# A change to a kernel

A Trainium2 kernel in raw Bass. Each change is traced through the code before it is run; then its result is given, and at the end why.

## The inputs

From the reference program:

~~~python
D_MODEL = 1024
BATCH = 1
SEQ = 1024
DEPTH = 2
GRID_W = 64
CTX_LEN = 256
N_EVEN = (DEPTH + 1) // 2
N_ODD = DEPTH // 2
N_MOD = 6
EPS = 1e-6
POOL_WINDOWS = (2, 4, 8, 16)
N_POOL = 4
POOL_GROUP = 3 * D_MODEL // 16
POOL_WIDTH = N_POOL * POOL_GROUP
FOURIER_WIDTH = D_MODEL // 4
AB_WIDTH = POOL_WIDTH + FOURIER_WIDTH
HEAD_DIM = 64
N_Q_HEADS = D_MODEL // 128
N_KV_HEADS = N_Q_HEADS // 4
GQA_GROUP = N_Q_HEADS // N_KV_HEADS
WINDOW = 128
BLOCK = 128
ROPE_THETA = 10000.0
RWKV_HEADS = D_MODEL // 128
RWKV_WIDTH = RWKV_HEADS * HEAD_DIM
DECAY_LORA = 64
AAA_LORA = 64
GATE_LORA = 128
GN_EPS = 64e-5
ATT_WIDTH = N_Q_HEADS * HEAD_DIM
KV_WIDTH = N_KV_HEADS * HEAD_DIM
CD_SIZES = (ATT_WIDTH, KV_WIDTH, KV_WIDTH, 3 * RWKV_WIDTH, DECAY_LORA, AAA_LORA, GATE_LORA)
CD_WIDTH = 2560
CD_OUT = ATT_WIDTH + RWKV_WIDTH
D_FF = 2816
kernel_name = 'hybrid_pool_fourier_swa_rwkv7_dit'
~~~

The reference program's inputs, by name, type and shape:

~~~text
x: float32 [1, 1024, 1024]
c: float32 [1, 1024]
ctx: float32 [1, 256, 1024]
c_ctx: float32 [1024]
ada_w: float32 [2, 1024, 6144]
ada_b: float32 [2, 6144]
norm1: float32 [2, 1024]
norm2: float32 [2, 1024]
ffn_up: float32 [2, 1024, 5632]
ffn_conv: float32 [2, 3, 5632]
ffn_down: float32 [2, 2816, 1024]
ab_w_in: float32 [1, 1024, 1024]
pool_w: float32 [1, 4, 192, 192]
pool_scale: float32 [1, 768]
fourier_w: float32 [1, 256, 256]
ab_w_out: float32 [1, 1024, 1024]
cd_w_in: float32 [1, 1024, 2560]
q_norm: float32 [1, 64]
k_norm: float32 [1, 64]
attn_sink: float32 [1, 8]
rwkv_conv: float32 [1, 3, 1536]
rwkv_w0: float32 [1, 2, 512]
rwkv_w2: float32 [1, 2, 64, 512]
rwkv_a0: float32 [1, 2, 512]
rwkv_a2: float32 [1, 2, 64, 512]
rwkv_k_k: float32 [1, 512]
rwkv_k_a: float32 [1, 512]
rwkv_r_k: float32 [1, 8, 64]
rwkv_lnx_w: float32 [1, 512]
rwkv_lnx_b: float32 [1, 512]
rwkv_g_up: float32 [1, 128, 512]
cd_w_out: float32 [1, 1024, 1024]
~~~

## The kernel

This version passes the check below. Parts that the changes do not touch are left out, as marked.

~~~python
import numpy as np
import concourse.bass as bass
from concourse import mybir
ALU = mybir.AluOpType
ACT = mybir.ActivationFunctionType
AX = mybir.AxisListType
F32 = mybir.dt.float32
F32R = mybir.dt.float32r
P = 128
D = 1024
KT = D // P
SEQ = 1024
CTX = 256
# ... lines 14 to 26 left out
class Chain:
    def __init__(self, eng, sem, base=0):
        self.eng, self.sem, self.n, self.base = eng, sem, 0, base
    def link(self, ins):
        ins.then_inc(self.sem, 1)
        self.n += 1
        self.eng.wait_ge(self.sem, self.n + self.base)
class Kernel:
    def __init__(self, nc, a, out):
# ... lines 36 to 38 left out
        self.sems = []
# ... lines 40 to 65 left out
        self.ps = nc.psum_tensor("ps", [P, 2, 4, 512], F32).__enter__()
    def place(self, name, shape, dt, at=None):
# ... lines 68 to 72 left out
    def sem(self, name):
        sem = self.nc.alloc_semaphore(name)
        self.sems.append(sem)
        return sem
    def phase_over(self):
        self.nc.clear_and_free_semaphores(self.sems)
        self.nc.all_engine_barrier(sem_only=True)
        self.sems = []
# ... lines 81 to 92 left out
class Weights:
# ... lines 94 to 107 left out
    def divide_one(self, pool, raw, slot, nth, turn, to=None):
        K = self.K
        hi, lo = to or (K.whi[:, slot, :], K.wlo[:, slot, :])
        pool.wait_ge(self.loaded[raw], 16 * (turn + 1))
# ... lines 112 to 116 left out
    mm = None
    w = slice(sub * P, (sub + 1) * P)
    for n, (wt, x) in enumerate([(K.whi, xhi), (K.whi, xlo), (K.wlo, xhi)]):
        for c, (at, width) in enumerate(cols):
# ... lines 121 to 132 left out
        mm = pe.matmul(bank[32 * j:32 * j + 32, :], K.cond[:, k, :], piece[:, i * 512:(i + 1) * 512],
                       start=k == 0, stop=k == KT - 1)
# ... lines 135 to 137 left out
        mm = pe.transpose(bank[:, b * P:(b + 1) * P], row[:, b * P:(b + 1) * P], K.eye[:, :])
# ... lines 139 to 146 left out
def gains_of(dve, K, n, conds=(0, 1)):
    part = 1 if n % 2 == 0 else 4
    g = K.S("norm").rearrange("p (n k) -> p n k", n=4)
    for c in conds:
        ins = dve.scalar_tensor_tensor(K.gs[:, n, :, c], K.mod[:, n // 2, part * KT:(part + 1) * KT, c],
                                       1.0, g[:, n, :], ALU.add, ALU.mult)
    return ins
class NormStream:
    CHUNKS = [(0, 512, 0), (512, 512, 0), (1024, 256, 1)]
# ... lines 156 to 168 left out
    def bank(self, c):
        return self.K.ps[:, c % 2, 3, :]
# ... lines 171 to 176 left out
        return sum(1 for i in range(8 * c + k) if i % 8 in self.POOL_KS)
    def by_dve(self, c, k):
        return 8 * c + k - self.pooled(c, k)
    def act_square(self, act, m):
# ... lines 181 to 183 left out
        to = self.acc[:, :] if m == 0 else self.sq[:, m % 2, :]
        act.activation(to, K.h[:, m, :], ACT.Square).then_inc(self.squared, 1)
# ... lines 186 to 190 left out
    def pe_sums(self, pe, c):
        at, w, _ = self.CHUNKS[c]
        pe.wait_ge(self.acc_done, KT - 1)
        if c >= 2:
            pe.wait_ge(self.scaled, 8 * (c - 1))
# ... lines 196 to 200 left out
        at, w, _ = self.CHUNKS[c]
# ... lines 202 to 205 left out
        at, w, _ = self.CHUNKS[c]
# ... lines 207 to 210 left out
        at, w, _ = self.CHUNKS[c]
# ... lines 212 to 217 left out
    def dve_scale(self, dve, c, k):
        at, w, _ = self.CHUNKS[c]
# ... lines 220 to 227 left out
        dve.scalar_tensor_tensor(self.t[:, i % self.RING, 0:w], self.K.h[:, k, at:at + w], self.gain(c, k),
                                 self.bank(c)[:, 0:w], ALU.mult, ALU.mult).then_inc(self.scaled, 1)
    def act_hi(self, act, c, k):
        at, w, _ = self.CHUNKS[c]
        i = 8 * c + k
        act.wait_ge(self.scaled, i + 1)
# ... lines 234 to 244 left out
        at, w, _ = self.CHUNKS[c]
# ... lines 246 to 250 left out
        at, w, _ = self.CHUNKS[c]
# ... lines 252 to 263 left out
        mm = pe.matmul(K.ps[:, slot, c, 0:width], wt[:, s, w], x[:, k, at:at + width],
                       start=start and n == 0, stop=stop and n == 2)
    return mm
class TokenNorm(NormStream):
# ... lines 268 to 280 left out
    def act_square(self, act, c, m):
        at, w, _ = self.CHUNKS[c]
# ... lines 283 to 289 left out
        to = self.accs[c % 2][:, 0:w] if m == 0 else self.sq[:, m % 2, 0:w]
        act.activation(to, self.K.h[:, m, at:at + w], ACT.Square).then_inc(self.squared, 1)
# ... lines 292 to 298 left out
    def pe_sums(self, pe, c):
        w = self.CHUNKS[c][1]
        pe.wait_ge(self.acc_done, (KT - 1) * (c + 1))
        if c >= 2:
            pe.wait_ge(self.scaled, KT * (c - 1))
# ... lines 304 to 319 left out
def start_phase(K):
# ... lines 321 to 325 left out
    row = K.place("ada_row0", [P, 512], F32, at=K.s_at + 28672)
# ... lines 327 to 351 left out
    with nc.Block() as block:
# ... lines 353 to 402 left out
        def _(act):
# ... lines 404 to 414 left out
            act.copy(row[:, :], K.ps[:, 0, 0, :]).then_inc(row_out, 1)
# ... lines 416 to 421 left out
            def evict(m):
                act.wait_ge(done, m + 1)
                z = bank_cols(K, m % 2)
                if m < 6:
                    act.copy(K.za[:, m, ZA_AT[0]:ZA_AT[0] + SEQ], z[:, 0:SEQ])
                    act.copy(K.za[:, m, ZA_AT[1]:ZA_AT[1] + CTX], z[:, SEQ:NT]).then_inc(stored, 1)
                else:
                    act.copy(K.zb[:, m - 6, :], z).then_inc(stored, 1)
            act.wait_ge(zeroed, 3)
            for m in range(KT):
                if m == 2:
                    for half in range(2):
                        act.wait_ge(g_done, half + 1)
                        act.copy(K.dft_g[:, half, :], K.ps[:, 1, 3, :]).then_inc(g_out, 1)
                evict(m)
                if m == 3:
                    act.wait_ge(piece_used, 16)
                    act.copy(row2[:, :], K.ps[:, 0, 3, :]).then_inc(row_out, 1)
                if m == 6:
                    act.wait_ge(piece_used, 32)
                    act.copy(row2[:, :], K.ps[:, 0, 3, :]).then_inc(row_out, 1)
# ... lines 443 to 561 left out
def add_gated(dve, K, layer, part, m, slot, segs):
    for c, (at, n) in enumerate(segs):
        ins = dve.scalar_tensor_tensor(K.h[:, m, at:at + n], bank_cols(K, slot)[:, at:at + n],
                                       K.part(layer, part, m, c), K.h[:, m, at:at + n], ALU.mult, ALU.add)
    return ins
class OutProduct:
# ... lines 568 to 573 left out
        self.chunks = self.norm.CHUNKS[0:n_chunks]
# ... lines 575 to 588 left out
        at = SEQ + (k % 2) * P
# ... lines 590 to 617 left out
    def round_y(self, act, c, k):
        at, w, _ = self.chunks[c]
# ... lines 620 to 622 left out
        act.copy(self.K.uhi[:, k, x], self.y[k][:, x]).then_inc(self.y_hi, 1)
    def split_y(self, dve, c, k):
        K = self.K
        at, w, _ = self.chunks[c]
# ... lines 627 to 631 left out
        at, w, _ = self.chunks[c]
# ... lines 633 to 656 left out
        for c, (at, w, cond) in enumerate(self.chunks):
# ... lines 658 to 694 left out
    for at, n in segs:
# ... lines 696 to 702 left out
class InProduct:
# ... lines 704 to 741 left out
        for c, (at, w) in enumerate(COLS[:2]):
# ... lines 743 to 764 left out
    def act(self, act):
# ... lines 766 to 778 left out
        for m in range(ZT + 1):
# ... lines 780 to 792 left out
            elif m == 18:
                act.activation(st[0:64, m % 3, :], z[0:64, :], ACT.Tanh)
                act.copy(st[64:128, m % 3, :], z[64:128, :]).then_inc(self.ready, 1)
            elif m == 19:
                act.activation(o, z, ACT.Sigmoid).then_inc(self.ready, 1)
            else:
                act.copy(o, z).then_inc(self.ready, 1)
# ... lines 800 to 841 left out
        at = 96 + (4 * e + r if r < 4 else 32 + 8 * e + 2 * (r - 4))
# ... lines 843 to 861 left out
def ffn_phase(K, tag, dram, layer, cols, segs, y_dram=None, out=None):
# ... lines 863 to 878 left out
    chunks = norm.CHUNKS[0:len(cols)]
# ... lines 880 to 883 left out
        at = tap0 + t * 44 + (q % 2) * FT + q // 2 + 2 * g
# ... lines 885 to 905 left out
    with nc.Block() as block:
        @block.sync
        def _(sp):
            proj.load(sp)
            W.load(sp)
            if out is not None:
# ... lines 912 to 915 left out
                sp.wait_ge(stored, 16 * KT * len(chunks))
# ... lines 917 to 920 left out
        def _(pool):
            all_ks = [(c, k) for c in range(len(cols)) for k in norm.POOL_KS]
            def up(g, par):
# ... lines 924 to 929 left out
                for q in range(4):
# ... lines 931 to 938 left out
                    turn = (2 * g if is_early(g) else 3 * g - 1) + q // 2
# ... lines 940 to 1068 left out
        def _(dve):
# ... lines 1070 to 1092 left out
            def down(g, par):
                for m in range(KT):
                    dve.wait_ge(down_done, 8 * g + m + 1)
                    if m == 1:
                        h = K.h[:, m, 0:SEQ].rearrange("p (b c) -> p b c", b=2)
                        ins = dve.scalar_tensor_tensor(h, K.ps[:, :, 3, :], K.part(layer, 5, m, 0), h, ALU.mult, ALU.add)
                        if ctx:
                            h = K.h[:, m, SEQ:NT]
                            ins = dve.scalar_tensor_tensor(h, K.ps[:, 1, 2, 0:CTX], K.part(layer, 5, m, 1), h, ALU.mult,
                                                           ALU.add)
                        ins.then_inc(added, 1)
# ... lines 1104 to 1124 left out
def pool_fourier_phase(K):
    nc, a = K.nc, K.a
    za, zb = K.za, K.zb
    HALF = SEQ // 2
# ... lines 1129 to 1145 left out
    yb_done, dve_own, ya_done, y_out, y_hi, y_split = [
        K.sem(f"mix_{x}") for x in ("yb", "dve_own", "ya", "y_out", "y_hi", "y_split")]
    outs = [(0, [0, 1]), (1, [0, 1, 2]), (2, [1, 2])]
    order = [6, 7] + list(range(6))
    with nc.Block() as block:
# ... lines 1151 to 1171 left out
        def _(pe):
# ... lines 1173 to 1216 left out
            for half in range(2):
                for o, ins in outs:
                    m = 3 * half + o
                    pe.wait_ge(y_out, max(2, m + 1))
# ... lines 1221 to 1228 left out
        def _(act):
            for t in range(NPQ):
                act.wait_ge(pq_done, t + 1)
                n = 256 if t == FT4 else 512
                act.copy(PQ[:, t, 0:n], K.ps[:, 1, t % 3, 0:n]).then_inc(pq_out, 1)
            for n, m in enumerate(order):
# ... lines 1235 to 1240 left out
                if m >= 6:
                    act.copy(even[:, m - 6, :], K.ps[:, 0, 2 * (m - 6), :])
                    act.copy(yt[:, HALF:HALF + 1], K.ps[:, 1, m - 6, CTX:CTX + 1])
                    act.copy(yt[:, SEQ:NT], K.ps[:, 1, m - 6, 0:CTX]).then_inc(y_out, 1)
                else:
                    act.activation(yt[:, :], bank_cols(K, m % 2), ACT.Identity,
                                   scale=K.S("pool_scale")[:, m:m + 1]).then_inc(y_out, 1)
        @block.vector
        def _(dve):
            for s, op in enumerate((ALU.add, ALU.subtract)):
                dve.tensor_tensor(fold[:, s, :, 1:HALF], zb[:, :, 1:HALF], zb[:, :, SEQ - 1:HALF:-1], op).then_inc(folded, 1)
# ... lines 1252 to 1254 left out
            for n, m in enumerate(order):
                dve.wait_ge(y_out, n + 1)
# ... lines 1257 to 1264 left out
def attention_phase(K):
# ... lines 1266 to 1269 left out
    at = [K.u_at]
# ... lines 1271 to 1275 left out
    X = buf("x", [P, NT + 2 * SEQ])
# ... lines 1277 to 1311 left out
    S = lambda n: K.sem("att_" + n)
# ... lines 1313 to 1325 left out
    CHUNKS = [(2, 0, 512), (2, SEQ, CTX), (0, 0, 512), (1, 0, 512), (2, 512, 512), (0, 512, 512), (1, 512, 512)]
# ... lines 1327 to 1330 left out
    bank = lambda n: K.ps[:, n // 4, n % 4, :]
# ... lines 1332 to 1341 left out
    def tiles(b):
        return keys(b) + [8, 9]
# ... lines 1344 to 1376 left out
    with nc.Block() as block:
# ... lines 1378 to 1406 left out
        def _(pool):
# ... lines 1408 to 1419 left out
            def low_of(c, blocks):
# ... lines 1421 to 1425 left out
                for hh in range(1 if c in (3, Q10B) else 2):
                    pool.wait_ge(q_hi, 2 * q_seq(c) + hh + 1)
                    src, dst = slice(64 * hh, 64 * hh + 64), slice(64 - 64 * hh, 128 - 64 * hh)
# ... lines 1429 to 1461 left out
        def _(pe):
# ... lines 1463 to 1477 left out
            def turn(c):
# ... lines 1479 to 1628 left out
        def _(act):
# ... lines 1630 to 1643 left out
            def high(c):
# ... lines 1645 to 1650 left out
                if x == 2:
                    act.copy(khi[:, g, col:col + w], X[:, r]).then_inc(k_hi, 1)
# ... lines 1653 to 1655 left out
                for hh in range(2):
                    q = slice(64 * hh, 64 * hh + 64)
                    act.copy(qs[q, 2 * x + hh, col:col + w], X[q, r]).then_inc(q_hi, 1)
# ... lines 1659 to 1675 left out
            def p_copy(b, j):
# ... lines 1677 to 1682 left out
                act.copy(pT[:, t % RING, :, :].rearrange("p h c -> p (h c)"), pt_ps(t)).then_inc(p_act, 1)
            def spread_out(b):
# ... lines 1685 to 1687 left out
                act.copy(rs[:, :], rs_ps).then_inc(rs_done, 1)
# ... lines 1689 to 1734 left out
        def _(dve):
# ... lines 1736 to 1752 left out
            def low_of(c):
# ... lines 1754 to 1760 left out
                for hh in ((1,) if c in (3, Q10B) else (0, 1)):
                    dve.wait_ge(q_hi, 2 * q_seq(c) + hh + 1)
                    src, dst = slice(64 * hh, 64 * hh + 64), slice(64 - 64 * hh, 128 - 64 * hh)
# ... lines 1764 to 1774 left out
            def maximum(b, h):
                g, i, s, n = b // NB, b % NB, b % 2, 4 * b + h
                dve.wait_ge(scored, n + 1)
                dve.reduce_max(mx[:, s, h:h + 1], s_ps(n)[:, 0:P * len(tiles(b))], AX.X).then_inc(maxed, 1)
# ... lines 1779 to 1849 left out
CL = 64
# ... lines 1851 to 1855 left out
TILES = PAIRS * TOK
RGROUPS = TILES // 2
LV = 5
NS = 3
GAP = 5
STAGES = 5 + 2 * LV
GN_EPS = 64e-5
class Rwkv:
    def __init__(self, K):
        self.K = K
        self.at, self.low = K.u_at, K.w_at
        keep, low = self.keep, self.low_keep
        self.AZ = K.place("rw_az", [P, NS, 4, P], F32, at=K.ring_at)
        self.PX = K.place("rw_px", [P, NS, 4, CL], F32, at=K.ring_at + 6144)
        self.M = K.place("rw_m", [P, NS, 4, CL], F32, at=K.ring_at + 12288)
        self.TS = low("ts", [P, NS, 22, CL])
        self.XT = low("xt", [P, NS, 4, CL])
        self.X = low("x", [P, NS, 2, P])
        self.TW = low("tw", [P, NS, 4, P])
        self.XT0 = keep("xt0", [P, NS, 4, CL])
        self.ar = keep("ar", [P, 3, 2, 2, 2, P])
# ... lines 1877 to 1880 left out
        self.HP = keep("HP", [P, 2, NC, CL])
# ... lines 1882 to 1886 left out
        self.S = keep("S", [P, 2, 2, CL])
# ... lines 1888 to 1895 left out
        self.cx = keep("cx", [P, 2, 256])
        self.e1 = keep("e1", [P, 2, 256])
        self.kk = keep("kk", [P, 256])
        self.km = keep("km", [P, 2, 256])
        self.bp = keep("bp", [P, 256])
        self.one = keep("one", [P, 2, 256])
# ... lines 1902 to 1904 left out
        self.mask = keep("mask", [P, 3, 2, CL])
        self.level = keep("level", [P, 7, CL])
# ... lines 1907 to 1922 left out
        t = self.K.place("rw_" + name, shape, F32, at=self.low)
        self.low += -(-4 * int(np.prod(shape[1:])) // 32) * 32
        assert self.low <= self.K.u_at, name
        return t
def rwkv_phase(K):
    nc, a = K.nc, K.a
    R = Rwkv(K)
    TS, AZ, M, PX, TW, XT0, XT, X = R.TS, R.AZ, R.M, R.PX, R.TW, R.XT0, R.XT, R.X
    def sems(name, n=NS):
# ... lines 1932 to 1939 stand in the diff
    (const_in, tail_in, eyes, one_set, halves, b1_ready, b1_read, b2_ready, b2_read, s_init, sg_done, kk2_done,
     c_done, cx_done, e_done, pend_done, x_done, km_done, inv_done, akk_done, scaled, sum_done, bp_done,
     be_done, squared, inv_v_done, shifted, moved, move_out, read, read_out, fin, y_early_in) = [K.sem("rw_" + n) for n in (
         "const_in", "tail_in", "eyes", "one_set", "halves", "b1_ready", "b1_read", "b2_ready", "b2_read",
         "s_init", "sg_done", "kk2_done", "c_done", "cx_done", "e_done", "pend_done", "x_done", "km_done",
         "inv_done", "akk_done", "scaled", "sum_done", "bp_done", "be_done", "squared", "inv_v_done", "shifted",
         "moved", "move_out", "read", "read_out", "fin", "y_early_in")]
    both = [(c, hp) for hp in range(2) for c in range(2)]
    HALF = [slice(0, 64), slice(64, 128)]
# ... lines 1949 to 1958 left out
    def latents_upto(g):
        return sum(latent_group(x) for x in range(g + 1))
# ... lines 1961 to 1963 left out
    FIRST, DRAIN, LAST = -2 * GAP, 5 * TILES + 10, 5 * TILES + 33
    def tile_at(k, age):
        i = k // GAP - age
        return (i, k % GAP + GAP * age) if 0 <= i < TILES else None
    def follow(k):
        i, e = (k - 16) // GAP, (k - 16) % GAP
        return (i // TOK, 2 * (i % TOK) + e // 2) if k >= 16 and i < TILES and e in (0, 2) else None
    def trail(k):
# ... lines 1972 to 1974 left out
        i, e = (k - 1) // GAP - TOK, (k - 1) % GAP
# ... lines 1976 to 2004 left out
        return ([(0, NC - 2 + n)] if n < 2 else []) + ([(1, 4 + n)] if 4 + n < NC else [])
    LAST_STEPS = [x for k in range(DRAIN, LAST) for x in last_steps(k)]
    LAST_MOVES = [x for x in LAST_STEPS if x[1] < NC - 1]
    def uses_b1(k):
        return bool(b1_job(k) or [x for x in scans(k) if x[2] < NC - 1 or latent(ORDER[direction(x[0], x[1])][x[2] // 2])])
    def turn_at(k):
        for age in range(NS):
            x = tile_at(k, age)
            if x is not None and 3 <= x[1] < 3 + 2 * LV and x[1] % 2:
# ... lines 2014 to 2021 stand in the diff
    def direction(which, p):
        return p % 2 if which == 0 else 1 - p % 2
# ... lines 2024 to 2042 stand in the diff
    def spread_read(g):
        return b1_after(slot_of(g, SPREAD))
    def sums_read(g):
        return b2_after(slot_of(g, SUMS))
    def bonus_read(g):
        return b1_after(slot_of(g, BONUS))
    def gate_read(g):
        while not latent_group(g):
            g -= 1
# ... lines 2052 to 2062 left out
    BETA, KAPPA, VALUE, BR, KA, KR = 0, 4, 8, 10, 14, 18
    def at(kind, h, d):
        return kind + 2 * d + h
# ... lines 2066 to 2073 left out
    def bank(s, b):
        return K.ps[:, s // 2, 2 * (s % 2) + b, :]
    def banks(s):
        return K.ps[:, s // 2, 2 * (s % 2):2 * (s % 2) + 2, :]
    B1, B2 = K.ps[:, 1, 2, :], K.ps[:, 1, 3, :]
    def units(ap):
        return ap.rearrange("p (h d) c -> p h d c", h=2)
    def over_heads(m):
        return m.rearrange("p (o d) c -> p o d c", o=1).to_broadcast([P, 2, 2, CL])
    def both_ways(x):
        return x.rearrange("p (o c) -> p o c", o=1).to_broadcast([P, 2, 256])
    def y_turns(s, turn):
        return sum(latent(token_tile(i)) for i in range(s, s + NS * turn, NS))
    SIDE = [slice(0, 64), slice(64, 128)]
    with nc.Block() as engines:
        @engines.sync
        def _(sp):
# ... lines 2091 to 2111 left out
            for g in range(RGROUPS):
                if g + 2 < RGROUPS:
                    sp.wait_ge(be_done, g + 1)
                    sp.wait_ge(bp_done, latents_upto(g))
                    if g:
                        sp.wait_ge(b2_read, gate_read(g))
                    load(g + 2)
                if g + 3 < RGROUPS:
                    i = 2 * g + 1
                    sp.wait_ge(turned[i % NS], i // NS + 1)
# ... lines 2122 to 2132 left out
            while done < 4 * PAIRS:
                p, j = done // 4, done % 4 + 1
                if done == 4 * PAIRS - 4:
                    i = TILES - 1
                    sp.wait_ge(o_out[i % NS], i // NS + 1)
                    sp.wait_ge(o_done[(i - 1) % NS], (i - 1) // NS + 1)
# ... lines 2139 to 2148 left out
        def _(pool):
# ... lines 2150 to 2157 left out
            pool.memset(R.one[:, 0, 0::CL], 0.0).then_inc(one_set, 1)
            pool.memset(R.one[:, 1, CL - 1::CL], 0.0).then_inc(one_set, 1)
# ... lines 2160 to 2163 left out
            for k in range(FIRST, LAST):
                g, r = prep(k)
                if g is not None and r == SUMS:
                    pool.wait_ge(b2_read, sums_read(g))
                    pool.tensor_tensor(R.inv[:, :], R.ss[:, :], R.expo[:, :], ALU.pow).then_inc(inv_done, 1)
                t = tail_at(k, 1)
                if t is not None:
                    n = tails_before(*t)
                    pool.wait_ge(b2_read, var_read(n))
                    pool.tensor_tensor(R.inv_v[:, :], R.sv[:, :], R.expo[:, :], ALU.pow).then_inc(inv_v_done, 1)
        @engines.tensor
        def _(pe):
# ... lines 2176 to 2186 left out
            def background(k):
                g, r = prep(k)
                if uses_b1(k):
                    pe.wait_ge(b1_read, B1_USED[k])
                    if lora_before(k) is not None:
                        pe.wait_ge(b2_read, b2_after(lora_before(k)))
                    for which, p, n in scans(k):
# ... lines 2194 to 2198 left out
                        pe.wait_ge(o_out[i % NS], i // NS + 1)
# ... lines 2200 to 2224 left out
            def last_scans(k):
                if k == DRAIN:
                    pe.wait_ge(b1_read, B1_USED[DRAIN])
                    for i in range(TILES - NS, TILES):
                        pe.wait_ge(o_out[i % NS], i // NS + 1)
                        pe.wait_ge(y_out[i % NS], y_turns(i % NS, i // NS + 1))
# ... lines 2231 to 2247 left out
            def rows(k):
                g, r = prep(k)
                if uses_b2(k):
                    pe.wait_ge(b2_read, b2_rows(k))
                    if g is not None and r in LORA:
# ... lines 2253 to 2256 left out
                        for part, side in ((0, 0), (1, 1), (0, 1), (1, 0)):
                            to = (B2[:, 0:256], B1[:, 256:512])[part]
                            mm = pe.matmul(to[SIDE[side], :], R.mats[SIDE[part], g // 5, way, 64 * side:64 * side + 64],
                                           R.wal[SIDE[part], g % 2, :], start=True, stop=True)
                    if g is not None and r == SUMS:
                        pe.wait_ge(kk2_done, g + 1)
                        pe.wait_ge(one_set, 8)
                        for tl in range(2):
                            mm = pe.matmul(B2[:, 2 * tl:2 * tl + 2], R.kk2[:, tl * P:(tl + 1) * P], R.heads[:, :],
                                           start=True, stop=True)
                    t = tail_at(k, 1)
                    if t is not None:
                        pe.wait_ge(squared, tails_before(*t) + 1)
                        for tl in range(2):
                            mm = pe.matmul(B2[:, 8 + 2 * tl:10 + 2 * tl], R.sq[:, tl * P:(tl + 1) * P], R.heads[:, :],
                                           start=True, stop=True)
                    if g is not None and r == GATE and latent_group(g):
                        n = sum(1 for x in range(g % 2, g + 1, 2) if latent_group(x))
                        pe.wait_ge(gl_in[g % 2], 16 * n)
                        mm = pe.matmul(B2[:, 0:256], R.mats[:, g // 5, 2, :], R.gl[:, g % 2, :], start=True, stop=True)
                    mm.then_inc(b2_ready, 1)
            def tile_step(k, age):
                i, n = tile_at(k, age)
                s, turn, t = i % NS, i // NS, token_tile(i)
                g, tl = i // 2, t % 2
                b0, b1 = bank(s, 0), bank(s, 1)
                ar = R.ar[:, g % 3, tl]
                def toks(c):
                    return slice(tl * P + 64 * c, tl * P + 64 * c + 64)
                if n == 0:
                    if turn:
                        pe.wait_ge(o_out[s], turn)
                        pe.wait_ge(y_out[s], y_turns(s, turn))
# ... lines 2290 to 2292 left out
                    flat = banks(s).rearrange("p b c -> p (b c)")
                    for d in range(2):
                        pe.transpose(flat[:, d * P:(d + 1) * P], ar[:, d, 0, :], K.eye[:, :])
                        for kind, src in enumerate((R.beta, R.kappa)):
                            pe.transpose(flat[:, 256 * (1 + kind) + d * P:256 * (1 + kind) + (d + 1) * P],
                                         src[:, g % 3, d, tl * P:(tl + 1) * P], K.eye[:, :])
                    mm = pe.transpose(flat[:, 768:896], R.v[:, g % 3, tl * P:(tl + 1) * P], K.eye[:, :])
                    mm.then_inc(turned[s], 1)
                elif n == 1:
# ... lines 2302 to 2318 stand in the diff
                    j = (n - 3) // 2
                    if j == 0:
# ... lines 2321 to 2326 stand in the diff
                            for d in range(2):
# ... lines 2328 to 2334 stand in the diff
                    mm.then_inc(b2_ready, 1)
                elif n < 3 + 2 * LV:
                    j = (n - 4) // 2
                    pe.wait_ge(b2_read, x_read(i, j))
                    pe.wait_ge(p_out[s], LV * turn + j + 1)
# ... lines 2340 to 2363 stand in the diff
                    for d in range(2):
                        for c, hp in both:
# ... lines 2366 to 2379 stand in the diff
                            for c, hp in both:
# ... lines 2381 to 2387 stand in the diff
                for what in PE_ORDER[k % 10]:
                    if what in AGES:
                        if tile_at(k, AGES.index(what)) is not None:
                            tile_step(k, AGES.index(what))
                    elif what == "b":
                        background(k)
                    else:
                        rows(k)
            for k in range(DRAIN, LAST):
# ... lines 2397 to 2400 left out
        def _(act):
# ... lines 2402 to 2413 left out
            def lora(k):
                g, r = prep(k)
                if g is not None and r in LORA:
# ... lines 2417 to 2422 left out
                    act.wait_ge(b2_ready, b2_after(k))
                    act.activation(R.sg[:, way, :], B2[:, 0:256], ACT.Tanh, bias=R.der[:, p, way:way + 1], scale=0.5)
                    act.activation(R.ta[:, way, :], B1[:, 256:512], ACT.Tanh, bias=R.der[:, p, 2 + way:3 + way],
                                   scale=0.5).then_inc(b2_read, 1)
                    act.wait_ge(b2_read, b2_after(k))
                    act.activation(R.sg[:, way, :], R.sg[:, way, :], ACT.Copy, bias=0.5, scale=0.5).then_inc(sg_done, 1)
            def sums(k):
                g, r = prep(k)
                t = tail_at(k, 1)
                if g is not None and r == SUMS or t is not None:
                    act.wait_ge(b2_ready, b2_after(k))
                    if t is not None:
# ... lines 2435 to 2438 left out
                        ins = act.activation(R.sv[:, :], B2[:, 8:12], ACT.Identity, bias=R.geps[:, 0:1], scale=1.0 / 64)
                    if g is not None and r == SUMS:
                        ins = act.activation(R.ss[:, :], B2[:, 0:4], ACT.Identity, bias=K.epsc[:, 0:1])
                    ins.then_inc(b2_read, 1)
            def keys(k):
                g, r = prep(k)
                if g is not None and r == LORA[1]:
                    p = g // 5
                    if g:
                        act.wait_ge(scaled, 3 * g)
# ... lines 2449 to 2451 left out
            def decays(k):
                g, r = prep(k)
                if g is not None and r == 4:
                    p = g // 5
                    at = group_cols(g) // CL
                    act.wait_ge(cx_done, g + 1)
                    act.activation(R.cx[:, :, :], R.cx[:, :, :], ACT.Exp, scale=-DECAY).then_inc(e_done, 1)
                    act.activation(R.e1[:, :, :], R.c[:, :, :], ACT.Exp, scale=-DECAY).then_inc(e_done, 1)
                    act.activation(R.pend[:, p % 2, 0, at:at + 4], R.c[:, 0, CL - 1::CL], ACT.Exp, scale=-DECAY)
                    act.activation(R.pend[:, p % 2, 1, at:at + 4], R.c[:, 1, 0::CL], ACT.Exp,
# ... lines 2462 to 2464 left out
            def gates(k):
                g, r = prep(k)
                if g is not None and r == GATE and latent_group(g):
                    at = group_cols(g)
                    act.wait_ge(b2_ready, b2_after(k))
# ... lines 2470 to 2472 left out
                    act.copy(R.gate[:, p % 2, at:at + 256], B2[:, 0:256]).then_inc(b2_read, 1)
# ... lines 2474 to 2478 left out
                    act.activation(R.sq[:, :], R.yc[:, n % 2, :], ACT.Square).then_inc(squared, 1)
            def tile_step(k, age):
                i, n = tile_at(k, age)
                s, turn, t = i % NS, i // NS, token_tile(i)
                b0, b1 = bank(s, 0), bank(s, 1)
                if n == 0:
                    act.wait_ge(turned[s], turn + 1)
                    act.copy(AZ[:, s, :, 0:64].rearrange("p (h d) c -> p d h c", d=2),
                             b0[:, 0:256].rearrange("p (d h c) -> p d h c", d=2, h=2))
# ... lines 2488 to 2503 stand in the diff
                elif n == 4 + 2 * LV and latent(t):
                    act.wait_ge(o_out[s], turn + 1)
                    p = i // TOK
                    if p:
                        j = i % TOK // 2
                        if j:
                            act.wait_ge(b1_read, centre_read(tails_before(p - 1, j)))
                    act.copy(R.Y[:, t * P:(t + 1) * P].rearrange("p (c x) -> p c x", c=2),
                             banks(s)[:, :, 384:448]).then_inc(y_out[s], 1)
            for k in range(FIRST, DRAIN):
                for what in ACT_ORDER[k % 10]:
                    if what in AGES:
                        if tile_at(k, AGES.index(what)) is not None:
# ... lines 2517 to 2535 left out
        def _(dve):
            eye = K.eye2[:, :].rearrange("p (o c) -> p o c", o=1).to_broadcast([P, NS * 4, CL])
            for x in (M, XT0):
                ins = dve.tensor_copy(x[:, :, :, :].rearrange("p s u c -> p (s u) c"), eye)
            ins.then_inc(eyes, 1)
            def background(k):
                g, r = prep(k)
                for which, x in ((0, follow(k)), (1, trail(k))):
                    if x is not None and x[1] == 0:
                        d = direction(which, x[0])
                        i = TOK * x[0] + ORDER[x[0] % 2].index(ORDER[d][0])
                        dve.wait_ge(o_out[i % NS], i // NS + 1)
# ... lines 2548 to 2553 left out
                for which, p, n in scans(k):
# ... lines 2555 to 2557 left out
                    if n < NC - 1:
                        dve.wait_ge(o_out[i % NS], i // NS + 1)
                        ins = dve.scalar_tensor_tensor(R.S[:, which, (n + 1) % 2, :], B1[:, which * 64:which * 64 + 64],
                                                 R.pend[:, p % 2, d, c:c + 1], R.HP[:, d, c, :], ALU.mult, ALU.add)
                for which, p, n in scans(k):
# ... lines 2563 to 2565 left out
                    if latent(t):
                        dve.wait_ge(y_out[i % NS], y_turns(i % NS, i // NS + 1))
                        y = R.Y[:, c * CL:(c + 1) * CL]
                        ins = dve.tensor_tensor(y, y, B1[:, 128 + which * 64:192 + which * 64], ALU.add)
                b = B1[:, 256:512]
                if g is not None and r == SPREAD:
                    ins = dve.scalar_tensor_tensor(R.kk[:, :], R.k_in[:, g % 2, :], R.vec[:, g // 5, 4:5], b, ALU.mult,
                                                   ALU.mult)
                if g is not None and r == BONUS and latent_group(g):
                    at = group_cols(g)
                    dve.wait_ge(v_in[g % 3], 16 * (g // 3 + 1))
                    ins = dve.tensor_tensor(R.bonus[:, g // 5 % 2, at:at + 256], b, R.v[:, g % 3, :], ALU.mult)
                t = tail_at(k, 0)
                if t is not None:
# ... lines 2580 to 2585 left out
                    ins = dve.scalar_tensor_tensor(R.yc[:, n % 2, :], b, -1.0 / 64, R.Y[:, at:at + 256], ALU.mult, ALU.add)
                t = tail_at(k, 2)
                if t is not None:
# ... lines 2589 to 2591 left out
                    ins = dve.scalar_tensor_tensor(R.z[:, n % 2, :], R.yc[:, n % 2, :], R.vec[:, p, 7:8], b, ALU.mult, ALU.mult)
                ins.then_inc(b1_read, 1)
            def last_scans(k):
                for which, n in last_steps(k):
# ... lines 2596 to 2606 left out
                    y = R.Y[:, c * CL:(c + 1) * CL]
                    dve.tensor_tensor(y, y, bank(1, n % 2)[:, 0:64] if which else bank(2, 1)[:, 0:64],
                                      ALU.add).then_inc(read_out, 1)
            def finish(k):
# ... lines 2611 to 2620 left out
                dve.wait_ge(b2_read, gate_read(5 * p + t[1]))
                dve.tensor_tensor(z, z, R.gate[:, p % 2, at:at + 256], ALU.mult).then_inc(fin, 1)
            def prepare(k):
# ... lines 2624 to 2636 left out
                if r == 3:
                    dve.wait_ge(c_done, 2 * g + 2)
                    dve.tensor_tensor(R.cx[:, :, :], R.c[:, :, :], R.sg[:, :, :], ALU.subtract).then_inc(cx_done, 1)
                    dve.wait_ge(x_done, g + 1)
                    dve.tensor_tensor(R.km[:, :, :], R.km[:, :, :], both_ways(R.k_in[:, b, :]), ALU.mult).then_inc(km_done, 1)
                if r == 4:
                    dve.wait_ge(b1_read, spread_read(g))
                    dve.wait_ge(x_done, g + 1)
                    dve.scalar_tensor_tensor(R.ta[:, :, :], R.ta[:, :, :], 1.0, both_ways(R.kk[:, :]), ALU.add,
                                             ALU.mult).then_inc(akk_done, 1)
                tiles = lambda x: x.rearrange("p d (t c) -> p t d c", t=2)
                if r == 5:
                    dve.wait_ge(e_done, 3 * g + 1)
                    if g >= 3:
# ... lines 2651 to 2658 stand in the diff
                if r == 6:
                    dve.wait_ge(r_in[b], 16 * (g // 2 + 1))
                    dve.tensor_tensor(R.ar[:, g % 3, :, :, 1, :], tiles(R.e1[:, :, :]), tiles(both_ways(R.r_in[:, b, :])),
                                      ALU.mult).then_inc(scaled, 1)
                    if latent_group(g):
                        n = latents_upto(g)
                        dve.tensor_tensor(R.bp[:, :], R.km[:, 0, :], R.km[:, 1, :], ALU.add).then_inc(sum_done, 1)
                        dve.wait_ge(sum_done, n)
                        dve.scalar_tensor_tensor(R.bp[:, :], R.r_in[:, b, :], R.vec[:, p, 6:7], R.bp[:, :], ALU.mult,
# ... lines 2668 to 2672 left out
            def tile_step(k, age):
                i, n = tile_at(k, age)
                s, turn, t = i % NS, i // NS, token_tile(i)
                b0, b1 = bank(s, 0), bank(s, 1)
                if n == 1:
                    dve.wait_ge(pairs[s], turn + 1)
                    dve.wait_ge(tail_in, 32)
                    dve.tensor_tensor(TS[:, s, BR:BR + 12, :].rearrange("p (q h) c -> p h q c", h=2),
                                      banks(s)[:, :, 128:512].rearrange("p h (q c) -> p h q c", c=CL),
                                      R.mask[:, :, :, :].rearrange("p (o k) d c -> p o (k d) c", o=1)
                                      .to_broadcast([P, 2, 6, CL]), ALU.mult).then_inc(masked[s], 1)
                    dve.copy_predicated(units(XT0[:, s]), over_heads(R.level[:, 0:2, :]).bitcast(mybir.dt.uint32),
                                        banks(s)[:, :, 0:128].rearrange("p h (d c) -> p h d c", d=2)
                                        ).then_inc(xt0_out[s], 1)
                elif n == 2:
                    dve.wait_ge(crossed[s], turn + 1)
                    dve.copy_predicated(units(M[:, s]), over_heads(R.mask[:, 1, ::-1, :]).bitcast(mybir.dt.uint32),
                                        banks(s)[:, :, 0:P].rearrange("p h (d c) -> p h d c", d=2)).then_inc(m_out[s], 1)
                elif 3 <= n < 3 + 2 * LV and n % 2 == 1:
                    j = (n - 3) // 2
                    dve.wait_ge(p_done[s], LV * turn + j + 1)
                    dve.tensor_tensor(PX[:, s].rearrange("p (b h) c -> p b h c", b=2),
                                      banks(s)[:, :, 0:128].rearrange("p b (h c) -> p b h c", h=2),
                                      R.level[:, 2 + j, :].rearrange("p (o q c) -> p o q c", o=1, q=1)
                                      .to_broadcast([P, 2, 2, CL]), ALU.mult).then_inc(p_out[s], 1)
                elif n == 4 + 2 * LV:
                    c0, p, g = 2 * t, i // TOK, i // 2
                    gq = banks(s)[:, :, 0:256].rearrange("p c (d x) -> p d c x", d=2)
                    hp = banks(s)[:, :, 256:384].rearrange("p c (d x) -> p d c x", d=2)
                    dve.wait_ge(o_done[s], turn + 1)
# ... lines 2703 to 2706 left out
                    ins = dve.tensor_tensor(R.HP[:, :, c0:c0 + 2, :], hp,
                                            R.pend[:, p % 2, :, c0:c0 + 2].rearrange("p d (c o) -> p d c o", o=1)
                                            .to_broadcast([P, 2, 2, 64]), ALU.mult)
                    if latent(t):
                        ins = dve.tensor_tensor(
# ... lines 2712 to 2714 left out
                    ins.then_inc(o_out[s], 1)
# ... lines 2716 to 2740 left out
def build(nc, a, out):
# ... lines 2742 to 2750 left out
    for f in phases[:STOP]:
        f()
        if K.sems:
# ... lines 2754 to 2779 left out
    two = lambda v: np.concatenate([v, v])[:, None]
# ... lines 2781 to 2826 left out
def _constants(arr, f):
# ... lines 2828 to 2845 left out
    src, dst = (np.arange(P) % CL)[:, None], np.arange(CL)[None, :]
# ... lines 2847 to 2849 left out
        before = src < dst if way == 0 else src > dst
# ... lines 2851 to 2881 left out
~~~

## The check

Each version is built for the chip and then run in the instruction-level simulator with its race detector on. The run must end, and the outputs must be finite and agree with the reference within bounds. A version can fail by a data race, a semaphore race, a deadlock, NaN or inf, wrong values, a read of memory that it has not written, or a refusal by the build. The simulator fills memory that was never written with NaN and refuses most reads of bytes that still belong to an earlier tile.

## Change 1, to the kernel above

~~~diff
--- before.py
+++ after.py
@@ -1932,8 +1932,8 @@
         return [K.sem(f"rw_{name}{s}") for s in range(n)]
     turned, tm_out, pairs, masked, xt0_out, crossed, m_out = [sems(n) for n in (
         "turned", "tm_out", "pairs", "masked", "xt0_out", "crossed", "m_out")]
-    p_done, p_out, sq_done, xt_out, w_done, w_out, o_done, o_out, y_out = [sems(n) for n in (
-        "p_done", "p_out", "sq_done", "xt_out", "w_done", "w_out", "o_done", "o_out", "y_out")]
+    p_done, p_out, sq_done, xt_out, z_done, z_out, w_done, w_out, o_done, o_out, y_out = [sems(n) for n in (
+        "p_done", "p_out", "sq_done", "xt_out", "z_done", "z_out", "w_done", "w_out", "o_done", "o_out", "y_out")]
     kwa_in, r_in, gl_in = [sems(n, 2) for n in ("kwa_in", "r_in", "gl_in")]
     v_in = sems("v_in", 3)
     stored = sems("stored", 2)
@@ -2014,8 +2014,6 @@
                 return x
         return None
     ZSTEP = 8
-    def z_at(k):
-        return any(x is not None and x[1] == ZSTEP for x in [tile_at(k, age) for age in range(NS)])
     def uses_b2(k):
         g, r = prep(k)
         return g is not None and (r in LORA or r == SUMS or r == GATE and latent_group(g)) or tail_at(k, 1) is not None
@@ -2024,19 +2022,17 @@
     B1_USED, B2_USED = {}, {}
     for k in range(FIRST, LAST):
         B1_USED[k] = sum(uses_b1(x) for x in range(FIRST, k))
-        B2_USED[k] = sum(uses_b2(x) + z_at(x) + (turn_at(x) is not None) for x in range(FIRST, k))
+        B2_USED[k] = sum(uses_b2(x) + (turn_at(x) is not None) for x in range(FIRST, k))
     def start_slot(which, p):
         return (50 * p + 16, 0) if which == 0 else (50 * (p + 1) + 1, 1)
     def b1_after(k):
         return B1_USED[k] + 1
-    def b2_turn(k):
-        return B2_USED[k] + z_at(k)
     def b2_rows(k):
-        return b2_turn(k) + (turn_at(k) is not None)
+        return B2_USED[k] + (turn_at(k) is not None)
     def b2_after(k):
         return b2_rows(k) + uses_b2(k)
     def x_read(i, j):
-        return b2_turn(GAP * i + 3 + 2 * j) + 1
+        return B2_USED[GAP * i + 3 + 2 * j] + 1
     def lora_before(k):
         slots = [slot_of(g, r) for g in range(RGROUPS) for r in LORA]
         return max([x for x in slots if x < k], default=None)
@@ -2302,17 +2298,18 @@
                     pe.wait_ge(tm_out[s], turn + 1)
                     for kind, src in enumerate((R.beta, R.kappa)):
                         for d in range(2):
+                            halves_of = ar[:, d, :, :].rearrange("p m (c x) -> p (m c) x", c=2)
                             for c, hp in both:
                                 to = bank(s, hp)[HALF[c], kind * 256:(kind + 1) * 256].rearrange("p (m d x) -> p d m x", m=2, d=2)
-                                mm = pe.matmul(to[:, d], src[HALF[hp], g % 3, d, toks(c)], ar[HALF[hp], d, :, HALF[c]],
-                                               start=True, stop=True)
+                                mm = pe.matmul(to[:, d], src[HALF[hp], g % 3, d, toks(c)],
+                                               halves_of[HALF[hp], c ^ d:3 + c:2 + c - (c ^ d), :], start=True, stop=True)
                     mm.then_inc(pairs[s], 1)
                 elif n == 2:
                     pe.wait_ge(masked[s], turn + 1)
                     pe.wait_ge(xt0_out[s], turn + 1)
                     for d in range(2):
                         for c, hp in both:
-                            mm = pe.matmul(bank(s, hp)[HALF[c], d * CL:(d + 1) * CL], ar[HALF[hp], d, 0, HALF[c]],
+                            mm = pe.matmul(bank(s, hp)[HALF[c], d * CL:(d + 1) * CL], ar[HALF[hp], d, 0, HALF[c ^ d]],
                                            R.beta[HALF[hp], g % 3, d, toks(c)], start=True, stop=True)
                     mm.then_inc(crossed[s], 1)
                 elif n < 3 + 2 * LV and n % 2 == 1:
@@ -2321,6 +2318,8 @@
                         pe.wait_ge(m_out[s], turn + 1)
                     else:
                         pe.wait_ge(xt_out[s], LV * turn + j)
+                    if n == ZSTEP + 1:
+                        pe.wait_ge(z_out[s], turn + 1)
                     xt = XT if j else XT0
                     for h in range(2):
                         for c in range(2):
@@ -2328,7 +2327,7 @@
                                 mm = pe.matmul(bank(s, c)[HALF[d], h * CL:(h + 1) * CL], M[HALF[c], s, 2 * h + d, :],
                                                xt[HALF[c], s, 2 * h + d, :], start=True, stop=True)
                     mm.then_inc(p_done[s], 1)
-                    pe.wait_ge(b2_read, b2_turn(k))
+                    pe.wait_ge(b2_read, B2_USED[k])
                     for h in range(2):
                         mm = pe.transpose(B2[:, 256 + h * P:256 + (h + 1) * P],
                                           xt[:, s, 2 * h:2 * h + 2, :].rearrange("p d c -> p (d c)"), K.eye[:, :])
@@ -2340,24 +2339,24 @@
                     for h in range(2):
                         for d in range(2):
                             for c in range(2):
-                                mm = pe.matmul(bank(s, d)[HALF[c], P + h * CL:P + (h + 1) * CL],
+                                to = c ^ d if j == LV - 1 else c
+                                mm = pe.matmul(bank(s, d)[HALF[to], P + h * CL:P + (h + 1) * CL],
                                                X[HALF[d], s, h, c * CL:(c + 1) * CL], PX[HALF[d], s, 2 * c + h, :],
                                                start=True, stop=True)
                     mm.then_inc(sq_done[s], 1)
                     if n == ZSTEP:
-                        pe.wait_ge(b2_read, B2_USED[k])
                         for h, d in HD:
                             for c in range(2):
-                                mm = pe.matmul(B2[HALF[c], (2 * h + d) * CL:(2 * h + d + 1) * CL],
+                                mm = pe.matmul(bank(s, c)[HALF[c ^ d], 384 + h * CL:384 + (h + 1) * CL],
                                                TS[HALF[c], s, at(KA, h, d), :], TS[HALF[c], s, VALUE + h, :],
                                                start=True, stop=True)
-                        mm.then_inc(b2_ready, 1)
+                        mm.then_inc(z_done[s], 1)
                 elif n == 3 + 2 * LV:
                     pe.wait_ge(xt_out[s], LV * (turn + 1))
                     for h, d in HD:
                         for c in range(2):
-                            mm = pe.matmul(bank(s, h)[HALF[c], d * P:(d + 1) * P], XT[HALF[c], s, 2 * h + d, :],
-                                           AZ[HALF[c], s, 2 * h + d, :], start=True, stop=True)
+                            mm = pe.matmul(bank(s, d)[HALF[c], h * P:(h + 1) * P], XT[HALF[c ^ d], s, 2 * h + d, :],
+                                           AZ[HALF[c ^ d], s, 2 * h + d, :], start=True, stop=True)
                     mm.then_inc(w_done[s], 1)
                 else:
                     pe.wait_ge(w_out[s], turn + 1)
@@ -2366,14 +2365,14 @@
                             gq = bank(s, c)[HALF[hp], d * P:(d + 1) * P]
                             to, x = (gq, BR + 1) if latent(t) else (gq[:, 0:CL], 1)
                             to = to.rearrange("p (k c) -> p k c", c=CL)
-                            mm = pe.matmul(to, TW[HALF[c], s, 2 * hp + d, 0:64],
+                            mm = pe.matmul(to, TW[HALF[c], s, 2 * d + hp, 0:64],
                                            TS[HALF[c], s, at(BETA, hp, d):at(BETA, hp, d) + x:BR, :], start=True, stop=True)
                         for c, hp in both:
                             pe.matmul(bank(s, c)[HALF[hp], 256 + d * CL:256 + (d + 1) * CL], TS[HALF[c], s, at(KAPPA, hp, d), :],
                                       TS[HALF[c], s, VALUE + hp, :], start=True, stop=False)
                         for c, hp in both:
                             mm = pe.matmul(bank(s, c)[HALF[hp], 256 + d * CL:256 + (d + 1) * CL],
-                                           TS[HALF[c], s, at(BETA, hp, d), :], TW[HALF[c], s, 2 * hp + d, 64:128],
+                                           TS[HALF[c], s, at(BETA, hp, d), :], TW[HALF[c], s, 2 * d + hp, 64:128],
                                            start=False, stop=True)
                     if latent(t):
                         for d in range(2):
@@ -2381,7 +2380,7 @@
                                 pe.matmul(bank(s, c)[HALF[hp], 384:448], TS[HALF[c], s, VALUE + hp, :],
                                           TS[HALF[c], s, at(KR, hp, d), :], start=d == 0, stop=False)
                             for c, hp in both:
-                                mm = pe.matmul(bank(s, c)[HALF[hp], 384:448], TW[HALF[c], s, 2 * hp + d, 64:128],
+                                mm = pe.matmul(bank(s, c)[HALF[hp], 384:448], TW[HALF[c], s, 2 * d + hp, 64:128],
                                                TS[HALF[c], s, at(BR, hp, d), :], start=False, stop=d == 1)
                     mm.then_inc(o_done[s], 1)
             for k in range(FIRST, DRAIN):
@@ -2488,16 +2487,21 @@
                     act.copy(TS[:, s, 0:10, :].rearrange("p k c -> p (k c)"),
                              banks(s).rearrange("p b c -> p (b c)")[:, 256:896]).then_inc(tm_out[s], 1)
                 elif 3 <= n < 3 + 2 * LV and n % 2 == 1:
-                    act.wait_ge(b2_ready, b2_turn(k) + 1)
+                    act.wait_ge(b2_ready, B2_USED[k] + 1)
                     act.copy(X[:, s].rearrange("p h c -> p (h c)"), B2[:, 256:512]).then_inc(b2_read, 1)
                 elif 3 < n < 3 + 2 * LV:
                     j = (n - 4) // 2
                     act.wait_ge(sq_done[s], LV * turn + j + 1)
+                    if n == ZSTEP:
+                        act.wait_ge(z_done[s], turn + 1)
                     act.copy(XT[:, s].rearrange("p (h d) c -> p d h c", d=2),
                              banks(s)[:, :, P:2 * P].rearrange("p d (h c) -> p d h c", h=2)).then_inc(xt_out[s], 1)
                     if n == ZSTEP:
-                        act.wait_ge(b2_ready, B2_USED[k] + 1)
-                        act.copy(AZ[:, s, :, 64:128], B2[:, 0:256].rearrange("p (u c) -> p u c", c=CL)).then_inc(b2_read, 1)
+                        for q in range(2):
+                            z = banks(s)[HALF[q], ::-1 if q else 1, 384:512]
+                            ins = act.copy(AZ[HALF[q], s, :, 64:128].rearrange("p (h d) c -> p d h c", d=2),
+                                           z.rearrange("p d (h c) -> p d h c", h=2))
+                        ins.then_inc(z_out[s], 1)
                 elif n == 3 + 2 * LV:
                     act.wait_ge(w_done[s], turn + 1)
                     act.copy(TW[:, s].rearrange("p (b i) c -> p b (i c)", b=2), banks(s)[:, :, 0:256]).then_inc(w_out[s], 1)
@@ -2651,8 +2655,12 @@
                         i = 2 * (g - 3) + 1
                         for x in (i - 1, i):
                             dve.wait_ge(o_out[x % NS], x // NS + 1)
-                    dve.tensor_tensor(R.ar[:, g % 3, :, :, 0, :], tiles(R.cx[:, :, :]), tiles(both_ways(R.kk[:, :])),
-                                      ALU.mult).then_inc(scaled, 1)
+                    chunks = lambda x: x.rearrange("p t (c x) -> p t c x", c=2)
+                    pairs_of = lambda x: x.rearrange("p (t c x) -> p t c x", t=2, c=2)
+                    for d in range(2):
+                        ins = dve.tensor_tensor(chunks(R.ar[:, g % 3, :, d, 0, :])[:, :, ::-1 if d else 1, :],
+                                                pairs_of(R.cx[:, d, :]), pairs_of(R.kk[:, :]), ALU.mult)
+                    ins.then_inc(scaled, 1)
                     dve.wait_ge(e_done, 3 * g + 3)
                     dve.wait_ge(km_done, g + 1)
                     dve.tensor_tensor(R.kappa[:, g % 3], R.km[:, :, :], R.c[:, :, :], ALU.mult).then_inc(scaled, 1)
~~~

### Trace

1. The hunks in order.
   - Semaphores `z_done` and `z_out` are added, three of each.
   - `z_at` and `b2_turn` go; `B2_USED`, `b2_rows` and `x_read` lose the z term.
   - Step n==1: the moving operand of the pair products comes from `halves_of`.
   - Step n==2: the stationary operand becomes `HALF[c ^ d]` of `ar` slot 0.
   - Odd steps: a `z_out` wait is added at n==9, and the B2 wait becomes `B2_USED[k]`.
   - Even steps: the last squaring writes half `c ^ d`, and z moves from B2 to `bank(s, c)` columns 384:512.
   - Step 13 uses `bank(s, d)` and half `c ^ d`; step 14 reads TW unit `2 * d + hp`.
   - ACT: the B2 wait changes, `z_done` is awaited, and z is copied by two half-partition copies.
   - DVE: `ar` slot 0 is written per direction, with the chunks reversed for d=1.

2. Names and counts. Eleven names meet eleven strings. `b2_turn` and `z_at` appear in no other printed line. Six more semaphores join roughly a hundred printed for this phase; the core has 256, of which some are reserved.

3. Does the DVE write fill all of `ar` slot 0? `R.ar` is [P, 3, 2, 2, 2, P], indexed group, tile, direction, m, token. `R.ar[:, g % 3, :, d, 0, :]` is [P, 2, 128], split into t, c, x; sources `R.cx[:, d, :]` and `R.kk` split 256 columns into t, c, x of 2, 2, 64. Shapes agree, with three free dimensions each. For d=0 chunk c lands in half c; for d=1 in half 1-c. So half q holds chunk `q ^ d`.

4. Does the count of `scaled` change? Only the second write increments: one there, one for kappa, one at r==6, so three per group, as `act.wait_ge(scaled, 3 * g)` expects. The first write carries no increment, but the Trainium skill, on PSUM, gives VectorE a strict FIFO queue, and its VectorE page says the next operation starts only when the pipe is empty. Neither write reads the other's output. The `o_out` waits for the tiles of group g-3 still stand before both.

5. The slice `c ^ d:3 + c:2 + c - (c ^ d)` over index 2m+half:
   - c=0, d=0: 0:3:2 gives 0, 2.
   - c=1, d=0: 1:4:2 gives 1, 3.
   - c=0, d=1: 1:3:1 gives 1, 2.
   - c=1, d=1: 0:4:3 gives 0, 3.
   
   The first entry is chunk c of slot 0 in its swapped place, and the second is chunk c of slot 1, which r==6 still writes unswapped. The output keeps its [64, 2, 64] form. Step n==2 likewise picks chunk c, so `masked`, XT0 and M receive the same data as before.

6. What does AZ hold? The transpose of `ar[:, d, 0, :]` puts half q, hence chunk `q ^ d`, on partition half q. AZ columns 0:64 therefore have chunk c on half `c ^ d`.

7. Does z cover its region? Each `bank(s, c)[HALF[c ^ d], 384 + h * CL:...]` is one of eight distinct 64-by-64 blocks: two banks, two halves, two h. All of 384:512 is written. On ACT, half q=0 holds direction d in bank d, which is natural order; half q=1 holds direction d in bank 1-d, which is `::-1`. The destination `(h d) c -> p d h c` has matching order. Chunk c of z thus lands on half `c ^ d`, agreeing with step 6. Both operands of each copy use the same partition half, and ScalarE may read PSUM.

8. Could z overwrite live data or collide? Columns 384:512 last held pair products; the n==2 wait on `masked[s]` follows their read. At n==8 the DVE read of 0:128 is behind `p_out[s]`. ACT might read sq while z is being written into the same bank; `act.wait_ge(z_done[s], turn + 1)` stands before the XT copy, so both products have ended. The next PE write to these banks, at n==9, waits for `xt_out` at LV*turn+3 and for `z_out` at turn+1. DVE's n==9 read follows `p_done`. No overlap remains.

9. Do different row tiles meet in one bank and quadrant? Squaring uses row half d in bank d; z uses row half c in bank c; n==9 uses row half c in bank c. Bank b sees row half b only. Step 13 writes bank d, half c, from row half `c ^ d`, one row tile per bank and half; the skill's PSUM page measured collisions per bank and 32-partition quadrant. The step 12 products were drained through `xt_out` before step 13. A start flag on z clears only bits, and no group is open in the bank then.

10. Is the last squaring consistent? At j=4 (n=12), the stationary columns of chunk c give output tokens of chunk c, now on half `c ^ d` of bank d. The eight blocks still cover 128:256 of both banks. XT then has chunk c on half `c ^ d`, and only step 13 reads this version; the odd step n=11 used the earlier, unswapped one. Step 13 contracts XT and AZ, both on `HALF[c ^ d]`, and writes HALF[c].

11. TW layout. `p (b i) c -> p b (i c)` maps bank b=d and column block h to unit 2d+h. All three reads in step 14 use `2 * d + hp`, with partitions HALF[c], so they match TS.

12. B2 counts. Per slot there is at most one turn, then at most one row job. With U=`B2_USED[k]`: PE waits for U reads before the turn, ACT waits for U+1 ready, and rows wait for U plus the turn. `x_read` for j=2 at tile i is `B2_USED[5i+7]+1`, the X copy of that turn. PE increments `b2_ready` and ACT `b2_read`, equally often without z. Each wait covers every earlier read of B2.

13. Can the slots deadlock? At k%5==3, steps 3, 8 and 13 of three tiles meet. The old turn waited for z's read, so z already came before the turn on both queues, and that order remains workable. PE at n==8 waits only for items of earlier slots; ACT at n==8 waits for PE's n==8; PE's n==9 comes a slot later. No cycle appears. `PE_ORDER` and `ACT_ORDER` are left out.

14. AZ reuse across turns: ACT rewrites columns 64:128 after its own earlier `w_done[s]` wait, which follows PE's last read; PE reads them at step 13, after the `z_out` wait at n==9.

15. Weighing. No fault was found in layout, order or counts. The riskiest new access is z in the tile's own banks next to the squaring, closed by `act.wait_ge(z_done[s], turn + 1)` and by PE's `z_out` wait. The forecast is a pass; the remaining doubt is in unprinted uses of the removed helpers and in the builder's treatment of the reversed PSUM bank step.

Verdict before the run: it passes the check (chance of passing: 86 in 100).

### Result

The version passed the check. It also gave the right result on a Trainium2 chip.

## Why change 1 passed

A near version failed with a data race:

~~~text
PsumBankConflict: PSUM bank conflict (core 0): PE WRITE(ps) and the earlier PE WRITE(ps) both use PSUM bank 0, partitions 64-95, and nothing orders them: the earlier instruction is PE instruction #8675 and engine PE is only synchronized with PE instructions through #8659. PSUM collision: two Tensor Engine matmuls from different row tiles (stationary operands at SBUF partitions 0 and 64, tiling mode 64x64) write the same PSUM bank quadrant (partitions 64-127 and 64-127) without ordering. The PE array runs different row tiles of one tiling mode concurrently; on trn2 this is NRT error 1004 (PSUM_COLLISION) at 4 or more fp32 columns per matmul and silently wrong sums at 1-2 columns.
[cut]
~~~

From that version to this one:

~~~diff
--- before.py
+++ after.py
@@ -2319,4 +2319,6 @@
                     else:
                         pe.wait_ge(xt_out[s], LV * turn + j)
+                    if n == ZSTEP + 1:
+                        pe.wait_ge(z_out[s], turn + 1)
                     xt = XT if j else XT0
                     for h in range(2):
@@ -2346,5 +2348,5 @@
                         for h, d in HD:
                             for c in range(2):
-                                mm = pe.matmul(bank(s, d)[HALF[c ^ d], 384 + h * CL:384 + (h + 1) * CL],
+                                mm = pe.matmul(bank(s, c)[HALF[c ^ d], 384 + h * CL:384 + (h + 1) * CL],
                                                TS[HALF[c], s, at(KA, h, d), :], TS[HALF[c], s, VALUE + h, :],
                                                start=True, stop=True)
@@ -2352,5 +2354,4 @@
                 elif n == 3 + 2 * LV:
                     pe.wait_ge(xt_out[s], LV * (turn + 1))
-                    pe.wait_ge(z_out[s], turn + 1)
                     for h, d in HD:
                         for c in range(2):
@@ -2492,10 +2493,14 @@
                     j = (n - 4) // 2
                     act.wait_ge(sq_done[s], LV * turn + j + 1)
+                    if n == ZSTEP:
+                        act.wait_ge(z_done[s], turn + 1)
                     act.copy(XT[:, s].rearrange("p (h d) c -> p d h c", d=2),
                              banks(s)[:, :, P:2 * P].rearrange("p d (h c) -> p d h c", h=2)).then_inc(xt_out[s], 1)
                     if n == ZSTEP:
-                        act.wait_ge(z_done[s], turn + 1)
-                        act.copy(AZ[:, s, :, 64:128].rearrange("p (h d) c -> p d h c", d=2),
-                                 banks(s)[:, :, 384:512].rearrange("p d (h c) -> p d h c", h=2)).then_inc(z_out[s], 1)
+                        for q in range(2):
+                            z = banks(s)[HALF[q], ::-1 if q else 1, 384:512]
+                            ins = act.copy(AZ[HALF[q], s, :, 64:128].rearrange("p (h d) c -> p d h c", d=2),
+                                           z.rearrange("p d (h c) -> p d h c", h=2))
+                        ins.then_inc(z_out[s], 1)
                 elif n == 3 + 2 * LV:
                     act.wait_ge(w_done[s], turn + 1)
~~~

The place most easily broken is z, moved out of B2 into the tile's own two banks. Each product contracts `TS[HALF[c], ...]`, so its stationary operand starts at partition 0 or 64 according to c. The passing line writes `bank(s, c)[HALF[c ^ d], ...]`: bank 0 of the pair receives only row half 0, bank 1 only row half 1.

The near version wrote `bank(s, d)[HALF[c ^ d], ...]`. For d=0 it put c=0 on half 0 and c=1 on half 1 of one bank. The squaring just before it fills `bank(s, d)` from row half d, so in bank 0 the squaring from partition 0 and z from partition 64 meet on half 1. The message reports that kind of pair: stationary operands at 0 and 64, one bank, partitions 64-127, with nothing ordering them. It does not name the code lines; squaring followed by z with c=1, d=0 is the likely pair. The rule is in the message and on the PSUM page: different row tiles of one tiling mode may not write one bank quadrant together.

Of the other differing lines, ACT's read of z through `::-1 if q else 1` follows from the bank choice. The two moved waits do not: in the near version too z shared its banks with squaring output, so ACT's XT copy could read a bank while z was being written. The `z_done` wait before the XT copy and the `z_out` wait at n==9 order those accesses.

The trace in hindsight. The forecast was right. Step 9 decided it: "Bank b sees row half b only" is true of squaring, z and the n==9 product, and step 7 checked the reversed read that this bank choice needs. Step 8 gave the `z_done` wait that keeps ACT's XT copy off the banks while z is written. Step 4 overstates one point: the VectorE page also says that the drain is no data-visibility fence and that a next operation that is not held starts earlier, so that quotation does not show that the first `ar` write has landed; the passing run shows that the one increment after the second write is enough. Steps 13 and 15 rested partly on the left-out `PE_ORDER` and `ACT_ORDER` and on unprinted uses of removed helpers; the run settles these, and the build's acceptance of the reversed PSUM bank step. The chip result was also right.

To carry over. When matmul output moves to another PSUM bank, tabulate the stationary operand's start partition against bank and output quadrant, including the matmuls just before and after it, since different row tiles of one tiling mode may not write one bank quadrant unordered.
